# A change to a kernel

A Trainium2 kernel in Tile. Each change is traced through the code before it is run; then its result is given, and at the end why.

## The inputs

From the reference program:

~~~python
D_MODEL = 1024
BATCH = 1
SEQ = 256
DEPTH = 2
CHUNK = 64
Q_BLOCK = 128
MEM_LEN = 256
ROPE_THETA = 10000.0
NORM_EPS = 1e-6
D_FF = 2816
DIFF_HEADS = 4
DIFF_HEAD_DIM = 64
DIFF_V_DIM = 2 * DIFF_HEAD_DIM
SB_HEADS = 8
SB_HEAD_DIM = 64
A_QK_WIDTH = 2 * DIFF_HEADS * DIFF_HEAD_DIM
A_V_WIDTH = DIFF_HEADS * DIFF_V_DIM
B_WIDTH = SB_HEADS * SB_HEAD_DIM
AB_SPLITS = (A_QK_WIDTH, 2 * A_QK_WIDTH, 2 * A_QK_WIDTH + A_V_WIDTH,
             2 * A_QK_WIDTH + A_V_WIDTH + B_WIDTH, 2 * A_QK_WIDTH + A_V_WIDTH + 2 * B_WIDTH)
AB_IN_WIDTH = 2 * A_QK_WIDTH + A_V_WIDTH + 3 * B_WIDTH
AB_MIX_WIDTH = A_V_WIDTH + B_WIDTH
MLA_HEADS = 16
MLA_Q_RANK = 512
MLA_KV_RANK = 256
MLA_NOPE_DIM = 64
MLA_ROPE_DIM = 32
MLA_V_DIM = 64
MLA_QK_DIM = MLA_NOPE_DIM + MLA_ROPE_DIM
XM_HEADS = 4
XM_HEAD_DIM = 128
XM_WIDTH = XM_HEADS * XM_HEAD_DIM
N_EVEN = (DEPTH + 1) // 2
N_ODD = DEPTH // 2
kernel_name = 'hybrid_diff_stickbreak_mla_macaron'
~~~

The reference program's inputs, by name, type and shape:

~~~text
x: float32 [1, 256, 1024]
mem: float32 [1, 256, 1024]
ffn_norm: float32 [2, 2, 1024]
ffn_w_gate: float32 [2, 2, 1024, 2816]
ffn_w_up: float32 [2, 2, 1024, 2816]
ffn_w_down: float32 [2, 2, 2816, 1024]
mix_norm: float32 [2, 1024]
ab_w_in: float32 [1, 1024, 3072]
ab_w_out: float32 [1, 1024, 1024]
diff_q_norm: float32 [1, 64]
diff_k_norm: float32 [1, 64]
diff_lambda_q1: float32 [1, 64]
diff_lambda_k1: float32 [1, 64]
diff_lambda_q2: float32 [1, 64]
diff_lambda_k2: float32 [1, 64]
diff_subln: float32 [1, 128]
mla_w_dq: float32 [1, 1024, 512]
mla_q_norm: float32 [1, 512]
mla_w_uq: float32 [1, 512, 1536]
mla_w_dkv: float32 [1, 1024, 288]
mla_kv_norm: float32 [1, 256]
mla_w_ukv: float32 [1, 256, 2048]
mla_qk_norm_q: float32 [1, 96]
mla_qk_norm_k: float32 [1, 96]
mla_w_o: float32 [1, 1024, 1024]
xm_norm: float32 [2, 1024]
xm_mem_norm: float32 [2, 1024]
xm_w_q: float32 [2, 1024, 512]
xm_w_kv: float32 [2, 1024, 1024]
xm_q_norm: float32 [2, 128]
xm_k_norm: float32 [2, 128]
xm_w_o: float32 [2, 512, 1024]
~~~

## The kernel

This version passes the check below. Parts that the changes do not touch are left out, as marked.

~~~python
import math
from collections import defaultdict
from contextlib import ExitStack, contextmanager
import numpy as np
import concourse.bass as bass
import concourse.tile as tile
from concourse import mybir
from concourse._compat import with_exitstack
F32 = mybir.dt.float32
F32R = mybir.dt.float32r
I32 = mybir.dt.int32
AF = mybir.ActivationFunctionType
ALU = mybir.AluOpType
AX = mybir.AxisListType
PSUM = bass.MemoryType.PSUM
P = 128
S = 256
D = 1024
KT = D // P
DFF = 2816
FT = DFF // P
EPS = 1e-6
LAMBDA_INIT = 0.8 - 0.6 * math.exp(-0.3 * 0)
ROPE_THETA = 10000.0
FF_GROUPS = ((0, 8), (8, 8), (16, 6))
G_FFN, G_MIX, G_XM, G_MEM = 0, 32, 48, 64
G_XQ, G_XK, G_SUB, G_CQ, G_CKV, G_MQ, G_MK = 80, 82, 84, 85, 89, 91, 92
NG = 93
R_DQ, R_DK, R_LQ1, R_LK1, R_LQ2, R_LK2, R_MQ, R_MK = 0, 64, 128, 192, 256, 320, 384, 480
NR = 576
C_ID, C_CA, C_SA, C_CM, C_SM, C_TRI, C_MQ, C_MK = 0, 128, 256, 384, 448, 512, 640, 768
NC_ = 1024
SLOTS_FFN = (10, 22)
FIRST = ("gate", 0, 0, 0)
SPLIT = 256
SPLIT_MIX = 512
DSTEP = 512
POOL_OF = {}
LOOK = 2
RAW = 2
BANKS = {"mm": 3, "s": 2, "t": 2, "o": 1}
WTIME = 4.41
SLOTS_MLA = (29, 11)
AB_ORDER = ('ka', 'qa', 'vb', 'va', 'k0', 'k1', 'v0')
T_ORDER = (0, 1)
KRAW = True
PREADD = True
EST_X0 = {'scale': 3.59, 'rq': 1.14, 'psd': 1.46, 'sp': 2.8, 'p1': 4.06, 'p2': 0, 'o': 1.32, 'src': 8.83}
EST_X1 = {'scale': 2.31, 'rq': 1.14, 'psd': 1.46, 'sp': 2.8, 'p1': 3.39, 'p2': 0.0, 'o': 1.18, 'src': 8.83}
EST_AB = {'b': 1.33, 'va': 1.47, 'rot': 14.92, 'st1': 6.44, 'st2': 0.14, 'z': 1.55, 'sto': 2.4, 'src': 0.79, 'T': 0.74, 'sp': 3.0, 'pc': 8.7, 'pcT': 1.4, 'po': 4.35, 'oa': 8.7, 'srco': 1.25}
PRIO_MLA = [1, 2, 4.2, 3.9, 4.4, 2.3]
PRIO_AB = [1, 6.1, 4.1, 6.9, 6.9, 0.5]
EST_MLA = {'latd': 1.52, 'scale': 11.0, 'r': 1.8, 'kr': 4.06, 'pk': 2.4, 'pv': 1.23, 'v': 1.73, 'k': 6.43, 'kT': 0.9, 'q': 7.82, 'qT': 2.38, 'cs': 3.11, 'sp': 6.25, 'p1': 3.36, 'p2': 0.68, 'p3': 0.75, 'o': 0.58, 'src': 0.8}
MLA_ORDER = (('k', 0), ('kv', 0), ('kv', 1), ('q', 0), ('q', 1), ('k', 1), ('q', 2), ('q', 3), ('v', 0))
HL = 3
COLUMNS = 28
X_AT = (COLUMNS, 0) + 7 * (COLUMNS,)
W_COLUMNS = {"ka": 28, "qa": 28, "va": 28, "vb": 28, "memk0": 28, "memv0": 28, "memk1": 28, "memv1": 28,
             "uq": 28, "ukv": 28, "qb": 56, "kb": 56}
SLOTS_MIX = (29, 11)
MEM_AT = (2, 4, 6, 8)
def _cols(w, c0, c1):
    k = w.shape[0] // P
    return w[:, c0:c1].reshape(k, P, c1 - c0).transpose(1, 0, 2).reshape(P, k * (c1 - c0))
def _halves(w, c0):
    return np.concatenate([_cols(w, c0, c0 + P), _cols(w, c0 + P, c0 + 2 * P)], 1)
def _plan():
    plan = []
    def add(key, width, fn):
        plan.append((key, width, fn))
    def ffn(l, j):
        for f in range(FT // 2):
            for nm in ("gate", "up"):
                cut = _halves if (nm, l, j, f) != FIRST else lambda w, c0: _cols(w, c0, c0 + 256)
                add((nm, l, j, f), 2048,
                    lambda a, nm=nm, f=f, cut=cut: cut(a["ffn_w_" + nm][l, j], f * 256))
        for dp in range(4):
            for g0, gn in FF_GROUPS:
                add(("down", l, j, dp, g0), gn * 256,
                    lambda a, dp=dp, g0=g0, gn=gn: _cols(
                        a["ffn_w_down"][l, j][g0 * P:(g0 + gn) * P], dp * 256, dp * 256 + 256))
    def simple(key, name, i, n, width=256):
        for c in range(n):
            add((key, c), 2048, lambda a, c=c: _cols(a[name][i], c * width, c * width + width))
    def halves(key, name, i, n, o=0):
        for c in range(n):
            add((key, c), 2048, lambda a, c=c: _halves(a[name][i], o + c * 256))
    def memkv(l, kind, cs=(0, 1)):
        for c in cs:
            c0 = c * 256 + (512 if kind == "v" else 0)
            add((f"mem{kind}{l}", c), 2048, lambda a, c0=c0: _cols(a["xm_w_kv"][l], c0, c0 + 256))
    ffn(0, 0)
    for key, c0 in (("qb", 1536), ("kb", 2048), *((k, {"vb": 2560, "qa": 0, "ka": 512, "va": 1024}.get(k)) for k in AB_ORDER)):
        if c0 is None:
            memkv(0, key[0], (int(key[1]),))
            continue
# ... lines 97 to 110 left out
    def ukv(a, hf):
        w = a["mla_w_ukv"][0].reshape(256, 16, 2, 64)[:, hf * 8:hf * 8 + 8]
        return _cols(w.transpose(0, 2, 1, 3).reshape(256, 1024), 0, 1024)
    for kind, i in MLA_ORDER:
        if kind == "v":
            memkv(1, "v", (i,))
        elif kind == "k":
            add(("memk1", i), 2048, lambda a, i=i: _cols(a["xm_w_kv"][1], i * 256, i * 256 + 256))
        elif kind == "kv":
            add(("ukv", i), 2048, lambda a, i=i: ukv(a, i))
        else:
# ... lines 122 to 129 left out
def trunk_kernel(ctx, tc, wflat, xT_d, xtok_d, memT_d, memtok_d, gains_d, rows_d, cst_d, out_d):
    nc = tc.nc
    V, A, PE, G = nc.vector, nc.scalar, nc.tensor, nc.gpsimd
    wpool = ctx.enter_context(tc.tile_pool(name="w", bufs=1))
    cpool = ctx.enter_context(tc.tile_pool(name="c", bufs=1))
    apool = ctx.enter_context(tc.tile_pool(name="a", bufs=1))
    ppool = ctx.enter_context(tc.tile_pool(name="p", bufs=1, space=PSUM))
    uid = [0]
    def nm(s):
        uid[0] += 1
        return f"{s}_{uid[0]}"
    def T(tag, shape, bufs, dt=F32, pool=apool):
        return pool.tile(shape, dt, tag=tag, bufs=bufs, name=nm(tag))
    ar = {}
    @contextmanager
    def arena(n32, n32r):
        with tc.tile_pool(name=nm("ar"), bufs=1) as pool:
            ar["f"] = [pool.tile([P, 512], F32, name=nm("slotf")) for _ in range(n32)]
            ar["rows"] = pool.tile([P, n32r * 512 + 64], F32R, name=nm("slotr"))
            ar["r"] = [ar["rows"][:, COLUMNS + i * 512:COLUMNS + (i + 1) * 512] for i in range(n32r)]
            ar["own"] = {}
            yield
            assert not ar["own"]
    def alloc(key):
        t = ar[key].pop(0)
        ar["own"][id(t)] = (key, t)
        return t
    def al():
        return alloc("f")
    def alr():
        return alloc("r")
    def rel(*ts):
        for t in ts:
            key, t = ar["own"].pop(id(t))
            ar[key].append(t)
    def sm():
        return T("sm", [P, 16], 24)
    def sl():
        return T("sl", [P, 16], 24)
    def ps_(tag):
        return T(tag, [P, 512], BANKS[tag], pool=ppool)
    plan = [(k, w) for k, w, _ in _plan()]
    index = {k: i for i, (k, _) in enumerate(plan)}
    offs, o = [], 0
    for _, w in plan:
# ... lines 175 to 178 left out
    def buffers(i):
        key, w = plan[i]
        small = w <= 256
        sfx, width = ("s", 256) if small else ("", 2048)
        raw = T("wr" + sfx, [P, width], 1 if small else RAW, F32, wpool)
        if small:
            return (raw, *(T(n + sfx, [P, width], 1, F32R, wpool) for n in ("wh", "wl")))
        o = W_COLUMNS.get(key[0], 0)
        return (raw, *(T(n, [P, width + 64], HL, F32R, wpool)[:, o:o + width] for n in ("wh", "wl")))
    def issue(i):
        raw, hi, lo = buffers(i)
        w = plan[i][1]
        name = plan[i][0][0] if isinstance(plan[i][0], tuple) else plan[i][0]
        step = SPLIT if name in ("gate", "up", "down") else SPLIT_MIX
        np_ = 0 if name in ("gate", "up", "down") else POOL_OF.get(name, 512)
        dstep = w if name in ("gate", "up", "down") else DSTEP
        src = wflat[offs[i]:offs[i] + P * w].rearrange("(p w) -> p w", p=P)
        for a in range(0, w, step):
            if a % dstep == 0:
                b = min(a + dstep, w)
                nc.sync.dma_start(raw[:, a:b], src[:, a:b])
            b = min(a + step, w)
            A.copy(hi[:, a:b], raw[:, a:b])
            e = G if a >= w - np_ else V
            e.tensor_tensor(out=lo[:, a:b], in0=raw[:, a:b], in1=hi[:, a:b].bitcast(F32), op=ALU.subtract)
        loaded[i] = (hi, lo)
    first = []
    pin = tc.keep_in_program_order
    def issue_part(i, h, n):
        if h == 0:
            first[:] = buffers(i)
            loaded[i] = tuple(first[1:])
            issued[0] = i + 1
        raw, hi, lo = first
        w = plan[i][1]
        a0, a1 = h * (w // n), (h + 1) * (w // n)
        nc.sync.dma_start(raw[:, a0:a1], wflat[offs[i]:offs[i] + P * w].rearrange("(p w) -> p w", p=P)[:, a0:a1])
        return lambda: split_part(raw, hi, lo, a0, a1)
    def split_part(raw, hi, lo, a0, a1):
        for a in range(a0, a1, SPLIT):
            pin(A.copy(hi[:, a:a + SPLIT], raw[:, a:a + SPLIT]))
            pin(V.tensor_tensor(out=lo[:, a:a + SPLIT], in0=raw[:, a:a + SPLIT],
                                in1=hi[:, a:a + SPLIT].bitcast(F32), op=ALU.subtract))
    def weight(key, n):
        i = index[key]
        while issued[0] <= min(i + LOOK, len(plan) - 1):
            issue(issued[0])
            issued[0] += 1
        hi, lo = loaded.pop(i)
        w = plan[i][1]
        return (hi[:, :w].rearrange("p (k n) -> p k n", n=n), lo[:, :w].rearrange("p (k n) -> p k n", n=n))
    def mm3(out, a, b, first, last, **kw):
        PE.matmul(out, a[0], b[0], start=first, stop=False, **kw)
        PE.matmul(out, a[0], b[1], start=False, stop=False, **kw)
        PE.matmul(out, a[1], b[0], start=False, stop=last, **kw)
        spend(3 * 0.109 * b[0].shape[-1] / 256)
    x = cpool.tile([P, KT, S], F32, name="x")
    gains = cpool.tile([P, 96], F32, name="gains")
    small = cpool.tile([P, 32], F32, name="small")
    nc.sync.dma_start(x[:, 0:2, :], xT_d[:, 0:2, :])
    A.preload_act_table_set("silu_and_others")
    cst = cpool.tile([P, 512], F32, name="cst")
    ident = cst[:, C_ID:C_ID + P]
    ones = cpool.tile([P, P], F32, name="ones")
    G.memset(ones, 1.0)
    nones = cpool.tile([P, P], F32, name="nones")
    G.memset(nones, -1.0)
    pw = ps_("o")
    for _ in range(13):
        PE.matmul(pw[:, 0:P], ones, ones, start=True, stop=True)
    mhalf = small[:, 0:8]
    G.memset(mhalf, -0.5)
    def gcol(c):
        return gains[:, c:c + 1]
    mq = cpool.tile([P, P], F32R, name="mq")
    mk = cpool.tile([P, S], F32R, name="mk")
    def mask(sp, t, b, n):
        w = P if t == 0 else S
        PE.matmul(sp.rearrange("p (a b) -> p a b", b=w)[:, :, w - 64:w], mq[b:b + n], mk[b:b + n, 0:512 * 64 // w],
                  start=True, stop=False, skip_group_check=True)
    tabs = {}
    ntri = cpool.tile([P, P], F32R, name="ntri")
    gqk, gsub, nlam, lam = small[:, 8:9], small[:, 9:10], small[:, 10:11], small[:, 12:16]
    def setup():
        rows_a, rows_b = al(), al()
        nc.sync.dma_start(rows_a[:, 0:384], rows_d[:, 0:384])
        nc.sync.dma_start(rows_b[:, 0:192], rows_d[:, 384:576])
        def rows(c0, w):
            return rows_a[:, c0:c0 + w] if c0 < 384 else rows_b[:, c0 - 384:c0 - 384 + w]
        for dst, c0, w in ((mq, C_MQ, P), (mk, C_MK, S), (ntri, C_TRI, P)):
            tmp = al()
            nc.sync.dma_start(tmp[:, :w], cst_d[:, c0:c0 + w])
            V.tensor_copy(dst, tmp[:, :w])
            rel(tmp)
        def rope_tables(name, c_cos, c_sin, r_gain, d):
            h = d // 2
            ta = cpool.tile([P, 2, d], F32, name=name + "a")
            tb = cpool.tile([P, 2, d], F32, name=name + "b")
            cs = cst[:, c_cos:c_cos + 2 * d].rearrange("p (t d) -> p t d", d=d)
            sn = cst[:, c_sin:c_sin + 2 * d].rearrange("p (t d) -> p t d", d=d)
            g = rows(r_gain, d).unsqueeze(1).to_broadcast([P, 2, d])
            G.tensor_tensor(out=ta, in0=cs, in1=g, op=ALU.mult)
            G.tensor_tensor(out=tb[:, :, 0:h], in0=sn[:, :, 0:h], in1=g[:, :, h:d], op=ALU.mult)
            G.tensor_tensor(out=tb[:, :, h:d], in0=sn[:, :, h:d], in1=g[:, :, 0:h], op=ALU.mult)
            return ta, tb
        tabs["dq"] = rope_tables("dq", C_CA, C_SA, R_DQ, 64)
        tabs["dk"] = rope_tables("dk", C_CA, C_SA, R_DK, 64)
        tabs["mq"] = rope_tables("mq", C_CM, C_SM, R_MQ + 64, 32)
        tabs["mk"] = rope_tables("mk", C_CM, C_SM, R_MK + 64, 32)
        V.memset(gqk, 1.0)
        V.tensor_tensor(out=gqk[0:64], in0=gcol(G_MQ)[0:64], in1=gcol(G_MK)[0:64], op=ALU.mult)
        V.tensor_scalar(out=gsub, in0=gcol(G_SUB), scalar1=1.0 - LAMBDA_INIT, scalar2=None, op0=ALU.mult)
        lt = al()
        V.tensor_tensor(out=lt[:, 0:64], in0=rows(R_LQ1, 64), in1=rows(R_LK1, 64), op=ALU.mult)
        V.tensor_tensor(out=lt[:, 64:128], in0=rows(R_LQ2, 64), in1=rows(R_LK2, 64), op=ALU.mult)
        V.tensor_reduce(out=lam[:, 0:2], in_=lt[:, 0:128].rearrange("p (a b) -> p a b", b=64), axis=AX.X, op=ALU.add)
        rel(lt, rows_a, rows_b)
    def lambda_of():
        pin(A.activation(lam[:, 2:4], lam[:, 0:2], AF.Exp))
        V.tensor_tensor(out=nlam, in0=lam[:, 3:4], in1=lam[:, 2:3], op=ALU.subtract)
        V.tensor_scalar(out=nlam, in0=nlam, scalar1=-LAMBDA_INIT, scalar2=None, op0=ALU.add)
# ... lines 300 to 305 left out
    INF = float("inf")
    def spend(n):
        od.cost += n
    def take(tag):
        ps = ps_(tag)
        i = min(range(len(od.bank[tag])), key=lambda i: od.bank[tag][i])
        od.bank[tag][i] = INF
        od.own[id(ps)] = (tag, i, ps)
        return ps
    def drop(ps, dur):
        tag, i, _ = od.own.pop(id(ps))
        od.pend.append((lambda t, tag=tag, i=i: od.bank[tag].__setitem__(i, t), dur))
    def signal(ev, dur):
        od.pend.append((lambda t, ev=ev: setattr(ev, "t", t), dur))
    def spawn(prio, gen):
        t = Order()
        t.gen, t.prio, t.seq = gen, prio, len(od.all)
        od.all.append(t)
        t.req = next(gen)
        t.ready = od.now + od.cost + t.req.get("lat", 0.0)
        od.live.append(t)
    def start_of(t):
        s = t.ready
        for k, v in t.req.items():
            if k == "after":
                for e in v:
                    s = max(s, INF if e.t is None else e.t)
            elif k == "w":
                s = max(s, weight_ready(v))
            elif k in od.bank and v:
                s = max(s, sorted(od.bank[k])[v - 1])
        return s
    def weight_ready(key):
        i = index[key]
        for j in range(len(od.wready), i + 1):
            free = od.wfree.get(j - HL, 0.0 if j - HL < od.w0 else INF)
            if free == INF:
                return INF
            od.wready.append(max(od.wready[j - 1], free) + WTIME)
        return od.wready[i]
    def run(first, tasks):
# ... lines 347 to 369 left out
        assert not od.own
    def rsqrt(v, n, dst=None):
        y = (dst or sm())[:, :n]
        G.tensor_tensor(out=y, in0=v, in1=mhalf[:, 0:n], op=ALU.pow)
        return y
    def colsum(items, get):
        ps = get("t")
        for c, blocks in enumerate(items):
            for k, b in enumerate(blocks):
                PE.matmul(ps[:, 2 * c:2 * c + 2], b, ones[:, 0:2], start=k == 0, stop=k == len(blocks) - 1)
                spend(0.22)
        return ps, ps[:, 0:2 * len(items):2]
    def split(hi, lo, src, g):
        return (A.activation(hi, src, AF.Identity, scale=g),
                V.scalar_tensor_tensor(out=lo, in0=src, scalar=g, in1=hi.bitcast(F32), op0=ALU.mult,
                                       op1=ALU.subtract))
    def split1(hi, lo, src):
        A.copy(hi, src)
        V.tensor_tensor(out=lo, in0=src, in1=hi.bitcast(F32), op=ALU.subtract)
    def rpair():
        return alr(), alr()
    class State:
        pass
    st = State()
    parts = [cpool.tile([P, KT * S + 64], F32R, name="x" + h) for h in "hl"]
    x_at = list(X_AT)
    def begin_phase():
        st.at = x_at.pop(0)
        st.nxt = [None] * KT
        st.acc = None
    def finish_dt(dt, gc, ps=None, factor=1.0):
        xd = x[:, dt, :]
        if ps is not None:
            with tc.high_priority():
                V.scalar_tensor_tensor(out=xd, in0=ps, scalar=factor, in1=xd, op0=ALU.mult, op1=ALU.add)
        if gc is None:
            nc.sync.dma_start(out_d[:, dt, :], xd)
            return
        h, l = (z[:, st.at + dt * S:st.at + dt * S + S] for z in parts)
        st.nxt[dt] = (h, l)
        if ps is None:
            return split(h, l, xd, gcol(gc + dt))
        with tc.high_priority():
            split(h, l, xd, gcol(gc + dt))
        def square(dst):
            A.activation(dst, xd, AF.Square)
        if st.acc is None:
            st.acc = T("acc", [P, S], 2)
            square(st.acc)
        else:
            sq = T("sq", [P, S], 2)
            square(sq)
            G.tensor_tensor(out=st.acc, in0=st.acc, in1=sq, op=ALU.add)
    def finish_phase(need_rb):
        st.xg = st.nxt
        acc = st.acc
        st.rs, st.var = sl()[:, 0:2], sl()[:, 0:2]
        st.rb = T("rb", [P, S], 1) if need_rb else None
        def norm(get=ps_):
            ps, cs = colsum([[acc[:, t * P:(t + 1) * P]] for t in range(2)], get)
            v = st.var
            with tc.high_priority():
                V.tensor_scalar(out=v, in0=cs, scalar1=1.0 / D, scalar2=EPS, op0=ALU.mult, op1=ALU.add)
                rsqrt(v, 2, st.rs)
            return ps
        st.todo = [norm] + ([spread] if need_rb else [])
    def spread(get=ps_):
        dg = al()
        with tc.high_priority():
            for t in range(2):
                V.tensor_scalar(out=dg[:, t * P:(t + 1) * P], in0=ident, scalar1=st.rs[:, t:t + 1],
                                scalar2=None, op0=ALU.mult)
        ps = get("t")
        PE.matmul(ps[:, 0:S], ones, dg[:, 0:S], start=True, stop=True)
        spend(0.43)
        A.copy(st.rb, ps[:, 0:S])
        rel(dg)
        return ps
    def tick(n=1):
        for _ in range(n):
            if st.todo:
                st.todo.pop(0)()
    def norm_task(ev):
        rs, rb = ev["rs"], ev["rb"]
        todo = list(st.todo)
        yield dict(t=1, lat=5.0)
        drop(todo[0](take), 0.6)
        signal(rs, 1.6)
        if len(todo) > 1:
            yield dict(t=1, after=[rs], lat=4.0)
            drop(todo[1](take), 0.8)
            signal(rb, 1.0)
    def latent_scale(cs, n, dim, var, extra=1.0):
        per = n // 2
        e = sm()[:, 0:2]
        V.tensor_scalar(out=e, in0=var, scalar1=EPS / extra ** 2, scalar2=None, op0=ALU.mult)
        v = sm()[:, :n]
        for t in range(2):
            V.tensor_scalar(out=v[:, t * per:(t + 1) * per], in0=cs[:, t * per:(t + 1) * per],
                            scalar1=1.0 / (dim * extra ** 2), scalar2=e[:, t:t + 1], op0=ALU.mult, op1=ALU.add)
        return rsqrt(v, n, sl())
    def fm_first(xg):
        w = weight(FIRST, P)
        ps = ps_("mm")
        for k in range(KT):
            for j in range(2):
                mm3(ps[:, j * S:(j + 1) * S], (w[0][:, k * 2 + j, :], w[1][:, k * 2 + j, :]),
                    xg[k], k == j == 0, k == KT - 1, skip_group_check=True)
        return ps
    EARLY = [(j, k) for j in range(2) for k in range(KT - 3)] + [(j, k) for k in range(KT - 3, KT) for j in range(2)]
    PLAIN = [(j, k) for j in range(2) for k in range(KT)]
    def fm(w, xg, between=None, order=PLAIN):
        ps = ps_("mm")
        for j, k in order:
            if (j, k) == (1, 0) and between:
                between()
            mm3(ps[:, j * S:(j + 1) * S], (w[0][:, j * KT + k, :], w[1][:, j * KT + k, :]),
                xg[k], j == k == 0 if order is EARLY else k == 0, k == KT - 1, skip_group_check=order is EARLY)
        return ps
    def fm_g(key, xg, order=PLAIN):
        yield dict(w=key, mm=1)
        w = weight(key, P)
        ps = take("mm")
        for i, (j, k) in enumerate(order):
            mm3(ps[:, j * S:(j + 1) * S], (w[0][:, j * KT + k, :], w[1][:, j * KT + k, :]),
                xg[k], j == k == 0 if order is EARLY else k == 0, k == KT - 1, skip_group_check=order is EARLY)
            if i % 4 == 3 and i < 2 * KT - 1:
                yield {}
        done(key)
        return ps
    def tm_g(key, xg):
        yield dict(w=key, mm=1)
        w = weight(key, 256)
        ps = take("mm")
        for t in range(2):
            for k in range(KT):
                a = tuple(z[:, t * P:(t + 1) * P] for z in xg[k])
                mm3(ps[:, t * S:(t + 1) * S], a, (w[0][:, k, :], w[1][:, k, :]), k == 0, k == KT - 1)
                if k % 4 == 3 and (t, k) != (1, KT - 1):
                    yield {}
        done(key)
        return ps
    def done(key):
        i = index[key]
        od.pend.append((lambda t: od.wfree.__setitem__(i, t), 0.0))
    def after(events, fn):
        yield dict(after=events)
        fn()
    def out_g(keyf, nchunk, groups, gc):
        begin_phase()
        per = KT // nchunk
        ws, left, pss = {}, {c: per for c in range(nchunk)}, {}
        def part(dt, g):
            _, src, rows_ = groups[g]
            w = ws[dt // per]
            j = dt % per
            for i, k in enumerate(rows_):
                mm3(pss[dt][:, 0:S], (w[0][:, k, j * P:(j + 1) * P], w[1][:, k, j * P:(j + 1) * P]),
                    src[i], g == 0 and i == 0, g == len(groups) - 1 and i == len(rows_) - 1)
            if g == len(groups) - 1:
                left[dt // per] -= 1
                if not left[dt // per]:
                    done(keyf(dt // per))
                ps = pss.pop(dt)
                finish_dt(dt, gc, ps[:, 0:S])
                drop(ps, 0.8)
        nw = BANKS["mm"]
        for win in [tuple(range(nw))] + [(dt,) for dt in range(nw, KT)]:
            for g, (ev, _, _) in enumerate(groups):
                for dt in win:
                    yield dict(after=[ev], w=keyf(dt // per), mm=int(g == 0))
                    if dt // per not in ws:
                        ws[dt // per] = weight(keyf(dt // per), per * P)
                    if g == 0:
                        pss[dt] = take("mm")
                    part(dt, g)
    def ffn(l, j, gc, need_rb, mem=None):
        xg, rb = st.xg, st.rb
        rbb = rb.unsqueeze(1).to_broadcast([P, 2, S])
        hs, tiles = [], []
        ahead = None
        for f in range(FT // 2):
            pg = (fm_first(xg) if ("gate", l, j, f) == FIRST else
                  ahead or fm(weight(("gate", l, j, f), P), xg, order=PLAIN if f else EARLY))
            ahead = None
            if f == 0:
                if l == j == 0:
                    pu = fm(weight(("up", l, j, f), P), xg)
                    ahead = fm(weight(("gate", l, j, 1), P), xg, tick)
                    setup()
                else:
                    tick()
                    pu = fm(weight(("up", l, j, f), P), xg)
                    tick()
            t = al()
            V.tensor_tensor(out=t.rearrange("p (a b) -> p a b", b=S), in0=pg.rearrange("p (a b) -> p a b", b=S),
                            in1=rbb, op=ALU.mult)
            s = al()
            A.activation(s, t, AF.Silu)
            rel(t)
            if f:
                pu = fm(weight(("up", l, j, f), P), xg)
            u = al()
            V.tensor_tensor(out=u.rearrange("p (a b) -> p a b", b=S), in0=pu.rearrange("p (a b) -> p a b", b=S),
                            in1=rbb, op=ALU.mult)
            V.tensor_tensor(out=u, in0=u, in1=s, op=ALU.mult)
            hh, hl = rpair()
            split1(hh, hl, u)
            rel(u, s)
            tiles += [hh, hl]
            for q in range(2):
                hs.append((hh[:, q * S:(q + 1) * S], hl[:, q * S:(q + 1) * S]))
            if mem is not None and f in MEM_AT:
                mem_gain(mem, MEM_AT.index(f))
        begin_phase()
        for dp in range(4):
            pss = [ps_("mm"), ps_("mm")]
            for g0, gn in FF_GROUPS:
                w = weight(("down", l, j, dp, g0), 256)
                for q in range(2):
                    for i in range(gn):
                        k = g0 + i
                        mm3(pss[q][:, 0:S], (w[0][:, i, q * P:(q + 1) * P], w[1][:, i, q * P:(q + 1) * P]),
                            hs[k], k == 0, k == FT - 1)
            for q in range(2):
                finish_dt(dp * 2 + q, gc, pss[q][:, 0:S], 0.5)
        rel(*tiles)
        if gc is not None:
            finish_phase(need_rb)
    def softmax(sps, w, rq_cols, norm=True, rq=None):
        n = len(rq_cols)
        nb, sums = sm(), sm()
        V.tensor_reduce(out=nb[:, 0:n], in_=sps.rearrange("p (a b) -> p a b", b=w), axis=AX.X, op=ALU.max,
                        negate=True)
        if rq is not None:
            V.tensor_tensor(out=nb[:, 0:n], in0=nb[:, 0:n], in1=rq, op=ALU.mult)
        else:
# ... lines 607 to 609 left out
        for i, r in enumerate(rq_cols):
            A.activation(p[:, i * w:(i + 1) * w], sps[:, i * w:(i + 1) * w], AF.Exp, bias=nb[:, i:i + 1],
                         scale=r, accum_out=sums[:, i:i + 1])
        V.reciprocal(out=sums[:, 0:n], in_=sums[:, 0:n])
        if norm:
# ... lines 615 to 618 left out
    def transpose4(srcs, rows_=P):
        ps = take("t")
        for i, s in enumerate(srcs):
            PE.transpose(ps[0:rows_, i * P:(i + 1) * P], s, ident)
            spend(0.11)
        return ps
    def evac(dst, src, i):
        if i % 2:
            A.copy(dst, src)
        else:
            V.tensor_copy(dst, src)
    memstate = {}
    mem_rows = cpool.tile([P, 8 * 512], F32R, name="mem")
    mem_hl = [mem_rows[:, i * 512:(i + 1) * 512] for i in range(8)]
    memstate["rs"], msum = small[:, 16:18], small[:, 20:24]
    def mem_gain(l, q):
        raw = al()
        nc.sync.dma_start(raw.rearrange("p (a b) -> p a b", b=S), memT_d[:, 2 * q:2 * q + 2, :])
        h, lo = mem_hl[2 * q:2 * q + 2]
        if q == 0:
# ... lines 639 to 646 left out
        mt = al()
        nc.sync.dma_start(mt, memtok_d[:, q // 2, (q % 2) * 512:(q % 2 + 1) * 512])
        A.activation(mt, mt, AF.Square, accum_out=msum[:, q:q + 1])
        rel(mt)
        if q == 3:
            v = sm()[:, 0:2]
            V.tensor_reduce(out=v, in_=msum.rearrange("p (a b) -> p a b", b=2), axis=AX.X, op=ALU.add)
            V.tensor_scalar(out=v, in0=v, scalar1=1.0 / D, scalar2=EPS, op0=ALU.mult, op1=ALU.add)
            rsqrt(v, 2, memstate["rs"])
    def mem_k(l, c, events):
        ps = yield from tm_g((f"memk{l}", c), memstate["x"])
        rm = memstate["rs"]
        def norm():
            yield dict(after=events)
# ... lines 661 to 665 left out
            G.tensor_tensor(out=sq, in0=k, in1=k, op=ALU.mult)
            v = sm()[:, 0:4]
            V.tensor_reduce(out=v, in_=sq.rearrange("p (a b) -> p a b", b=P), axis=AX.X, op=ALU.add)
            V.tensor_scalar(out=v, in0=v, scalar1=1.0 / P, scalar2=EPS, op0=ALU.mult, op1=ALU.add)
            r = rsqrt(v, 4)
            k3 = k.rearrange("p (a b) -> p a b", b=P)
            V.tensor_tensor(out=k3, in0=k3, in1=r.unsqueeze(2).to_broadcast([P, 4, P]), op=ALU.mult)
# ... lines 673 to 681 left out
    def mem_v(l, c, vts, event, events):
        ps = yield from tm_g((f"memv{l}", c), memstate["x"])
        rm = memstate["rs"]
        for t in range(2):
            A.activation(vts[t][:, c * S:(c + 1) * S], ps[:, t * S:(t + 1) * S], AF.Identity,
                         scale=rm[:, t:t + 1])
        drop(ps, 1.2)
        signal(event, 1.2)
        done_v.add((f"memv{l}", c))
    def cross(l, gc):
        EST_X = (EST_X0, EST_X1)[l]
        xg = st.xg
        ev = defaultdict(Event)
        rm, rqs, qts, srcs = memstate["rs"], {}, {}, [[], []]
        vts = memstate.pop("v", None) or [al(), al()]
        def scale(c, sq):
            yield dict(t=1, lat=EST_X['scale'], after=[ev["rs"]])
            ps, cs = colsum([[sq[:, j * S + t * P:j * S + (t + 1) * P]] for t in range(2) for j in range(2)], take)
            rqs[c] = latent_scale(cs, 4, P, st.var, P ** -0.5)
            rel(sq)
            drop(ps, 0.8)
            signal(ev["rq", c], EST_X['rq'])
        def products():
            for c in range(2):
                ps = yield from fm_g((f"xq{l}", c), xg, PLAIN if c else EARLY)
                q = al()
                A.activation(q, ps, AF.Identity, scale=gcol(G_XQ + l))
                sq = al()
                A.activation(sq, ps, AF.Square)
                drop(ps, EST_X['psd'])
                qts[c] = q
# ... lines 713 to 771 left out
        V.tensor_tensor(out=d3, in0=s3, in1=ta[:, t, :].unsqueeze(1).to_broadcast([P, nh, d]), op=ALU.mult)
        V.tensor_tensor(out=d3, in0=d3, in1=tmp, op=ALU.add)
        rel(tm_)
    def mixer_ab(gc):
        xg, rs, rb = st.xg, st.rs, st.rb
        ev = defaultdict(Event)
        bT = {"qb": {}, "kb": {}}
# ... lines 779 to 782 left out
        def add_src(i, hh, hl):
            tiles.extend([hh, hl])
            srcs[i] += [(hh[:, j * S:(j + 1) * S], hl[:, j * S:(j + 1) * S]) for j in range(2)]
        def products():
            for key in ("qb", "kb"):
                for c in range(2):
                    ps = yield from fm_g((key, c), xg, EARLY if (key, c) == ("qb", 0) else PLAIN)
                    if (key, c) == ("qb", 0):
                        tc.keep_in_program_order(A.preload_act_table_set("natural_log_exp_and_others"))
                        lambda_of()
                    def evac_b(key=key, c=c, ps=ps):
                        d = al()
                        V.scalar_tensor_tensor(out=d.rearrange("p (a b) -> p a b", b=S),
                                               in0=ps.rearrange("p (a b) -> p a b", b=S),
                                               scalar=0.125 if key == "qb" else 1.0,
                                               in1=rb.unsqueeze(1).to_broadcast([P, 2, S]),
                                               op0=ALU.mult, op1=ALU.mult)
                        bT[key][c] = d
                        drop(ps, 0.9)
                        signal(ev[key, c], EST_AB['b'])
                    spawn(0, after([ev["rb"]], evac_b))
            for key in AB_ORDER:
# ... lines 805 to 812 left out
                for c in range(2):
                    ps = yield from tm_g((key, c), xg)
                    if dst is None and c == 0:
                        raw[key] = [al(), al()]
                    for t in range(2):
                        A.activation((dst or raw[key])[t][:, c * S:(c + 1) * S], ps[:, t * S:(t + 1) * S],
                                     AF.Identity, scale=rs[:, t:t + 1])
                    drop(ps, 1.2)
                    signal(ev[key, c], EST_AB['va'])
                if dst is None:
                    rotate(key)
            yield from out_g(lambda c: ("ab_o", c), 4,
                             [(ev["src", i], srcs[i], (r, r + 1)) for i, r in enumerate((4, 6, 0, 2))], gc)
        def rotate(key):
            tab = tabs["dq" if key == "qa" else "dk"]
            r = sl()
            for t in range(2):
                sq = al()
                A.activation(sq, raw[key][t], AF.Square)
                v = sm()[:, 0:8]
                V.tensor_reduce(out=v, in_=sq.rearrange("p (a b) -> p a b", b=64), axis=AX.X, op=ALU.add)
# ... lines 834 to 848 left out
        def strict(z):
            dg = z.rearrange("p (a b) -> p a b", b=S)[:, :, 0:P]
            G.affine_select(out=dg, in_=dg, pattern=[[0, 2], [1, P]], compare_op=ALU.is_gt, fill=0.0,
                            base=0, channel_multiplier=-1)
# ... lines 853 to 909 left out
        def turn(key):
            qkT[key] = []
            for g in range(2):
                yield dict(t=1, after=[ev[key]])
                pt = transpose4([rot[key][t][:, (2 * g + j) * P:(2 * g + j + 1) * P]
                                 for j in range(2) for t in range(2)])
                d = al()
                evac(d, pt, g)
                qkT[key].append(d)
                drop(pt, 0.9)
                signal(ev[key + "T", g], EST_AB['T'])
            rel(*rot[key])
        def head(key, n, t0, t1):
            c0 = ((n // 2) % 2) * S
            b = (n % 2) * 64
            return qkT[key][n // 4][b:b + 64, c0 + t0:c0 + t1]
# ... lines 926 to 993 left out
        def turn_o(g):
            yield dict(t=1, after=[ev["oa", t] for t in range(2)])
            pt = transpose4([oa[t][:, (2 * g + j) * P:(2 * g + j + 1) * P] for j in range(2) for t in range(2)])
            hh, hl = rpair()
            split(hh, hl, pt, gsub)
            add_src(2 + g, hh, hl)
            drop(pt, 1.4)
            signal(ev["src", 2 + g], EST_AB['srco'])
# ... lines 1002 to 1008 left out
    def mixer_mla(gc):
        xg, rs = st.xg, st.rs
        ev = defaultdict(Event)
        tiles, srcs = [], [[] for _ in range(4)]
# ... lines 1013 to 1016 left out
        def latent(key, gc0, ps):
            pairs, sqs = lat[key]
            hh, hl = lat_rows.pop(0), lat_rows.pop(0)
            for j in range(2):
                sl_ = slice(j * S, (j + 1) * S)
                split(hh[:, sl_], hl[:, sl_], ps[:, sl_], gcol(gc0 + j))
                pairs.append((hh[:, sl_], hl[:, sl_]))
            sq = al()
            A.activation(sq, ps, AF.Square)
            sqs.append(sq)
            drop(ps, EST_MLA['latd'])
        def scale(key, dim):
            yield dict(t=1, lat=EST_MLA['scale'], after=[ev["rs"]])
            sqs = lat[key][1]
            if PREADD:
# ... lines 1032 to 1035 left out
            else:
                ps, cs = colsum([[q[:, j * S + t * P:j * S + (t + 1) * P] for q in sqs for j in range(2)]
                                 for t in range(2)], take)
            rl[key] = latent_scale(cs, 2, dim, st.var)
            rel(*sqs)
            drop(ps, 0.8)
            signal(ev["r" + key], EST_MLA['r'])
        def shared_key(krT):
            yield dict(t=1, lat=EST_MLA['kr'], after=[ev["rs"]])
            pt = take("t")
            for t in range(2):
                PE.transpose(pt[:, t * 32:(t + 1) * 32], krT[0:32, t * P:(t + 1) * P], ident[0:32, 0:32])
            spend(0.1)
            kr = kk["kr"] = al()
            for t in range(2):
                A.activation(kr[:, t * 32:(t + 1) * 32], pt[:, t * 32:(t + 1) * 32], AF.Identity, scale=rs[:, t:t + 1])
            drop(pt, 0.8)
            sq = al()
            A.activation(sq[:, 0:64], kr[:, 0:64], AF.Square)
            ssr = kk["ssr"] = sl()[:, 0:2]
            V.tensor_reduce(out=ssr, in_=sq[:, 0:64].rearrange("p (a b) -> p a b", b=32), axis=AX.X, op=ALU.add)
            V.tensor_scalar(out=ssr, in0=ssr, scalar1=1.0 / 96, scalar2=EPS, op0=ALU.mult, op1=ALU.add)
            for t in range(2):
                rope_full(kr[:, t * 32:(t + 1) * 32], kr[:, 64 + t * 32:64 + (t + 1) * 32], tabs["mk"], t, 1)
            rel(krT, sq)
            signal(ev["kr"], 1.5)
        def keys(hf, t, pk, pv):
# ... lines 1063 to 1066 left out
            sq, kraw, v = al(), al(), al()
            A.activation(sq, pk, AF.Square, scale=rc[:, t:t + 1])
            if KRAW:
                A.activation(kraw, pk, AF.Identity, scale=rc[:, t:t + 1])
# ... lines 1071 to 1073 left out
            vt[hf].append(v)
            vv = sm()[:, 0:8]
            V.tensor_reduce(out=vv, in_=sq.rearrange("p (a b) -> p a b", b=64), axis=AX.X, op=ALU.add)
            V.tensor_scalar(out=vv, in0=vv, scalar1=1.0 / 96, scalar2=kk["ssr"][:, t:t + 1], op0=ALU.mult, op1=ALU.add)
            rel(sq)
            r = rsqrt(vv, 8)
            kz = [al(), al()]
            kf[hf].append(kz)
            if KRAW:
                rk, ksrc = r, kraw
            else:
                rk, ksrc = sm()[:, 0:8], pk
                G.tensor_scalar(out=rk, in0=r, scalar1=rc[:, t:t + 1], scalar2=None, op0=ALU.mult)
            for a in range(2):
# ... lines 1088 to 1111 left out
        def queries(n, t, ps):
# ... lines 1113 to 1119 left out
            sq = al()
            A.activation(sq[:, 0:384], z[:, 0:384], AF.Square)
            v = sm()[:, 0:4]
            V.tensor_reduce(out=v, in_=sq[:, 0:384].rearrange("p (a b) -> p a b", b=96), axis=AX.X, op=ALU.add)
            V.tensor_scalar(out=v, in0=v, scalar1=96 * EPS, scalar2=None, op0=ALU.add)
            rsqrt(v, 4, rqs[n][:, t * 4:(t + 1) * 4])
            qr = z[:, 0:384].rearrange("p (a b) -> p a b", b=96)[:, :, 64:96]
            tmp = al()
# ... lines 1128 to 1138 left out
        def products():
            ps = yield from fm_g("ckv", xg, EARLY)
            tc.keep_in_program_order(A.preload_act_table_set("natural_log_exp_and_others"))
            latent("ckv", G_CKV, ps)
            spawn(0, scale("ckv", 256))
            yield dict(w="kr", mm=1)
            w = weight("kr", 32)
            ps = take("mm")
            for k in range(KT):
                mm3(ps[0:32, 0:S], (w[0][:, k, :], w[1][:, k, :]), xg[k], k == 0, k == KT - 1)
            done("kr")
            krT = al()
# ... lines 1151 to 1153 left out
            for c in range(2):
                ps = yield from fm_g(("dq", c), xg)
                latent("cq", G_CQ + 2 * c, ps)
            spawn(0, scale("cq", 512))
# ... lines 1158 to 1162 left out
        def mem_product(c):
            yield from mem_k(1, c, [])
        def mem_values(c):
            if c == 0:
                memstate["v"] = [al(), al()]
            yield from mem_v(1, c, memstate["v"], Event(), [])
        def kv_product(hf):
            yield dict(w=("ukv", hf))
            w = weight(("ukv", hf), 1024)
            for t in range(2):
                yield dict(mm=2)
                pk, pv = take("mm"), take("mm")
                for pz, c0 in ((pk, 0), (pv, 512)):
                    for k in range(2):
# ... lines 1177 to 1182 left out
        def q_product(n):
            yield dict(w=("uq", n))
            w = weight(("uq", n), 384)
            for t in range(2):
                yield dict(mm=1)
                ps = take("mm")
                for k in range(4):
                    mm3(ps[:, 0:384], tuple(z[:, t * P:(t + 1) * P] for z in lat["cq"][0][k]),
                        (w[0][:, k, :], w[1][:, k, :]), k == 0, k == 3)
                spawn(0, queries(n, t, ps))
            done(("uq", n))
# ... lines 1194 to 1238 left out
            yield dict(o=1, lat=EST_MLA["o"], after=[ev["v", hf, t] for t in range(2)])
            po = take("o")
            for g in range(2):
                for kt in range(2):
                    for j in range(2):
                        h = 2 * g + j
                        hv = (c * 4 + h) * 64
                        PE.matmul(po[j * 64:j * 64 + 64, g * S + kt * P:(g + 1) * S], vt[hf][kt][:, hv:hv + 64],
                                  pT[2][:, h * P:(h + 1) * P] if kt else pT[g][:, j * S:(j + 1) * S],
                                  start=kt == 0, stop=kt == 1, skip_group_check=True)
            spend(1.6)
            rel(*pT)
            hh, hl = rpair()
            split1(hh, hl, po)
            tiles.extend([hh, hl])
            srcs[n] += [(hh[:, j * S:(j + 1) * S], hl[:, j * S:(j + 1) * S]) for j in range(2)]
            drop(po, 1.3)
            signal(ev["src", n], EST_MLA["src"])
            if c == 1:
                rel(*vt[hf], *kT[hf])
        run("ckv", [(0, norm_task(ev))] + [(PRIO_MLA[n], attend(n)) for n in range(4)]
            + [(PRIO_MLA[4 + hf], turn_k(hf)) for hf in range(2)] + [(9, products())])
        rel(kk["kr"], *tiles)
        finish_phase(False)
    ctx.enter_context(tc.manual_schedule(engines={mybir.EngineType.PE}))
    with arena(*SLOTS_FFN):
        begin_phase()
        for h in range(4):
            if h:
                nc.sync.dma_start(x[:, 2 * h:2 * h + 2, :], xT_d[:, 2 * h:2 * h + 2, :])
            split_w = issue_part(0, h, 4)
            if h == 0:
                nc.sync.dma_start(gains[:, 0:NG], gains_d)
            for dt in (2 * h, 2 * h + 1):
                for made in finish_dt(dt, G_FFN):
                    pin(made)
            split_w()
        for h in range(2):
            issue_part(1, h, 2)()
        st.xg = st.nxt
        st.rs, st.var, st.rb = sl()[:, 0:2], sl()[:, 0:2], T("rb", [P, S], 1)
        ss = sm()
        for q in range(4):
            xt = al()
            nc.sync.dma_start(xt, xtok_d[:, q // 2, (q % 2) * 512:(q % 2 + 1) * 512])
            A.activation(xt, xt, AF.Square, accum_out=ss[:, q:q + 1])
            rel(xt)
        nc.sync.dma_start(cst, cst_d[:, 0:512])
        V.tensor_reduce(out=st.var, in_=ss[:, 0:4].rearrange("p (a b) -> p a b", b=2), axis=AX.X, op=ALU.add)
        V.tensor_scalar(out=st.var, in0=st.var, scalar1=1.0 / D, scalar2=EPS, op0=ALU.mult, op1=ALU.add)
        rsqrt(st.var, 2, st.rs)
        st.todo = [spread]
        ffn(0, 0, G_MIX, True, 0)
    with arena(*SLOTS_MIX):
        mixer_ab(G_XM)
        cross(0, G_FFN + 8)
    with arena(*SLOTS_FFN):
        ffn(0, 1, G_FFN + 16, True)
        ffn(1, 0, G_MIX + 8, False, 1)
    with arena(*SLOTS_MLA):
        mixer_mla(G_XM + 8)
        cross(1, G_FFN + 24)
    with arena(*SLOTS_FFN):
        ffn(1, 1, None, False)
def _constants():
    c = np.zeros((P, NC_), np.float32)
    c[:, C_ID:C_ID + P] = np.eye(P)
    j, k = np.arange(P)[:, None], np.arange(P)[None, :]
    c[:, C_TRI:C_TRI + P] = np.where(j >= k, -1.0, 0.0)
    for d, cc, cs in ((64, C_CA, C_SA), (32, C_CM, C_SM)):
        inv = (1.0 / (np.float32(ROPE_THETA) ** (np.arange(0, d, 2, dtype=np.float32) / np.float32(d)))).astype(np.float32)
        ang = (np.arange(S, dtype=np.float32)[:, None] * inv[None, :]).astype(np.float32)
        cos, sin = np.cos(ang), np.sin(ang)
        for t in range(2):
            r = slice(t * P, (t + 1) * P)
            c[:, cc + t * d:cc + (t + 1) * d] = np.concatenate([cos[r], cos[r]], 1)
            c[:, cs + t * d:cs + (t + 1) * d] = np.concatenate([-sin[r], sin[r]], 1)
    for row in (0, 64):
# ... lines 1317 to 1319 left out
def _pack(a):
# ... lines 1321 to 1323 left out
    for _, w, fn in plan:
        flat[o:o + P * w].reshape(P, w)[...] = fn(a)
        o += P * w
    g = np.zeros((P, NG), np.float32)
    def put(c0, v):
        v = v.reshape(-1, P)
        g[:, c0:c0 + v.shape[0]] = v.T
# ... lines 1331 to 1345 left out
    def feat(m):
        return np.ascontiguousarray(m.reshape(S, KT, P).transpose(2, 1, 0))
    def tok(m):
        return np.ascontiguousarray(m.reshape(2, P, D).transpose(1, 0, 2))
    return {"wflat": flat, "xT": feat(a["x"][0]), "xtok": tok(a["x"][0]), "memT": feat(a["mem"][0]),
            "memtok": tok(a["mem"][0]), "gains": g, "rows": rows, "cst": _constants()}
def kernel(**inputs):
    import concourse.bacc as _bacc
# ... lines 1354 to 1356 left out
    args = [nc.dram_tensor(n, v.shape, mybir.dt.from_np(v.dtype), kind="ExternalInput").ap()
            for n, v in arrays.items()]
    out = nc.dram_tensor("out", (P, KT, S), F32, kind="ExternalOutput").ap()
    with tile.TileContext(nc) as tc:
        trunk_kernel(tc, *args, out)
    r = _run(nc, [arrays], core_ids=[0])
# ... lines 1363 to 1365 left out
~~~

## The check

Each version is built for the chip and then run in the instruction-level simulator with its race detector on. The run must end, and the outputs must be finite and agree with the reference within bounds. A version can fail by a data race, a semaphore race, a deadlock, NaN or inf, wrong values, a read of memory that it has not written, or a refusal by the build. The simulator fills memory that was never written with NaN and refuses most reads of bytes that still belong to an earlier tile. Tile gives a tile its slot at its first write; tiles of one tag take their slots in the order in which the code first writes them, while other ready work may be reordered; a deadlock over slots is found when the kernel is built.

## Change 1, to the kernel above

~~~diff
--- before.py
+++ after.py
@@ -204,14 +204,13 @@
         loaded[i] = (hi, lo)
     first = []
     pin = tc.keep_in_program_order
-    def issue_part(i, h, n):
-        if h == 0:
+    def issue_part(i, a0, a1):
+        if a0 == 0:
             first[:] = buffers(i)
             loaded[i] = tuple(first[1:])
             issued[0] = i + 1
         raw, hi, lo = first
         w = plan[i][1]
-        a0, a1 = h * (w // n), (h + 1) * (w // n)
         nc.sync.dma_start(raw[:, a0:a1], wflat[offs[i]:offs[i] + P * w].rearrange("(p w) -> p w", p=P)[:, a0:a1])
         return lambda: split_part(raw, hi, lo, a0, a1)
     def split_part(raw, hi, lo, a0, a1):
@@ -235,7 +234,8 @@
     x = cpool.tile([P, KT, S], F32, name="x")
     gains = cpool.tile([P, 96], F32, name="gains")
     small = cpool.tile([P, 32], F32, name="small")
-    nc.sync.dma_start(x[:, 0:2, :], xT_d[:, 0:2, :])
+    nc.scalar.dma_start(gains[:, 0:NG], gains_d)
+    nc.sync.dma_start(x[:, 0:1, :], xT_d[:, 0:1, :])
     A.preload_act_table_set("silu_and_others")
     cst = cpool.tile([P, 512], F32, name="cst")
     ident = cst[:, C_ID:C_ID + P]
@@ -244,7 +244,7 @@
     nones = cpool.tile([P, P], F32, name="nones")
     G.memset(nones, -1.0)
     pw = ps_("o")
-    for _ in range(13):
+    for _ in range(10):
         PE.matmul(pw[:, 0:P], ones, ones, start=True, stop=True)
     mhalf = small[:, 0:8]
     G.memset(mhalf, -0.5)
@@ -261,6 +261,7 @@
     gqk, gsub, nlam, lam = small[:, 8:9], small[:, 9:10], small[:, 10:11], small[:, 12:16]
     def setup():
         rows_a, rows_b = al(), al()
+        nc.sync.dma_start(cst[:, P:512], cst_d[:, P:512])
         nc.sync.dma_start(rows_a[:, 0:384], rows_d[:, 0:384])
         nc.sync.dma_start(rows_b[:, 0:192], rows_d[:, 384:576])
         def rows(c0, w):
@@ -478,8 +479,8 @@
         return ps
     EARLY = [(j, k) for j in range(2) for k in range(KT - 3)] + [(j, k) for k in range(KT - 3, KT) for j in range(2)]
     PLAIN = [(j, k) for j in range(2) for k in range(KT)]
-    def fm(w, xg, between=None, order=PLAIN):
-        ps = ps_("mm")
+    def fm(w, xg, between=None, order=PLAIN, tag="mm"):
+        ps = ps_(tag)
         for j, k in order:
             if (j, k) == (1, 0) and between:
                 between()
@@ -543,20 +544,40 @@
                     if g == 0:
                         pss[dt] = take("mm")
                     part(dt, g)
+    def first_norm():
+        ss = sm()
+        for q in range(4):
+            xt = al()
+            nc.sync.dma_start(xt, xtok_d[:, q // 2, (q % 2) * 512:(q % 2 + 1) * 512])
+            A.activation(xt, xt, AF.Square, accum_out=ss[:, q:q + 1])
+            rel(xt)
+        nc.sync.dma_start(ident, cst_d[:, C_ID:C_ID + P])
+        with tc.high_priority():
+            V.tensor_reduce(out=st.var, in_=ss[:, 0:4].rearrange("p (a b) -> p a b", b=2), axis=AX.X, op=ALU.add)
+            V.tensor_scalar(out=st.var, in0=st.var, scalar1=1.0 / D, scalar2=EPS, op0=ALU.mult, op1=ALU.add)
+            rsqrt(st.var, 2, st.rs)
     def ffn(l, j, gc, need_rb, mem=None):
         xg, rb = st.xg, st.rb
         rbb = rb.unsqueeze(1).to_broadcast([P, 2, S])
         hs, tiles = [], []
         ahead = None
         for f in range(FT // 2):
-            pg = (fm_first(xg) if ("gate", l, j, f) == FIRST else
-                  ahead or fm(weight(("gate", l, j, f), P), xg, order=PLAIN if f else EARLY))
+            first_ = l == j == 0
+            pu = None
+            if ahead and f:
+                pg, pu = ahead
+            elif first_ and f == 0:
+                pg = fm_first(xg)
+            else:
+                pg = fm(weight(("gate", l, j, f), P), xg, order=PLAIN if f else EARLY,
+                        tag="s" if first_ and f == 2 else "mm")
             ahead = None
             if f == 0:
-                if l == j == 0:
+                if first_:
+                    first_norm()
                     pu = fm(weight(("up", l, j, f), P), xg)
-                    ahead = fm(weight(("gate", l, j, 1), P), xg, tick)
-                    setup()
+                    ahead = (fm(weight(("gate", l, j, 1), P), xg),
+                             fm(weight(("up", l, j, 1), P), xg, tick, tag="s"))
                 else:
                     tick()
                     pu = fm(weight(("up", l, j, f), P), xg)
@@ -567,8 +588,10 @@
             s = al()
             A.activation(s, t, AF.Silu)
             rel(t)
-            if f:
+            if pu is None:
                 pu = fm(weight(("up", l, j, f), P), xg)
+            if first_ and f == 3:
+                setup()
             u = al()
             V.tensor_tensor(out=u.rearrange("p (a b) -> p a b", b=S), in0=pu.rearrange("p (a b) -> p a b", b=S),
                             in1=rbb, op=ALU.mult)
@@ -1263,30 +1286,18 @@
     ctx.enter_context(tc.manual_schedule(engines={mybir.EngineType.PE}))
     with arena(*SLOTS_FFN):
         begin_phase()
-        for h in range(4):
-            if h:
-                nc.sync.dma_start(x[:, 2 * h:2 * h + 2, :], xT_d[:, 2 * h:2 * h + 2, :])
-            split_w = issue_part(0, h, 4)
-            if h == 0:
-                nc.sync.dma_start(gains[:, 0:NG], gains_d)
-            for dt in (2 * h, 2 * h + 1):
+        for k0, k1 in ((0, 1), (1, 2), (2, 4), (4, 6), (6, 8)):
+            if k0:
+                nc.sync.dma_start(x[:, k0:k1, :], xT_d[:, k0:k1, :])
+            split_w = issue_part(0, k0 * 256, k1 * 256)
+            for dt in range(k0, k1):
                 for made in finish_dt(dt, G_FFN):
                     pin(made)
             split_w()
         for h in range(2):
-            issue_part(1, h, 2)()
+            issue_part(1, h * 1024, (h + 1) * 1024)()
         st.xg = st.nxt
         st.rs, st.var, st.rb = sl()[:, 0:2], sl()[:, 0:2], T("rb", [P, S], 1)
-        ss = sm()
-        for q in range(4):
-            xt = al()
-            nc.sync.dma_start(xt, xtok_d[:, q // 2, (q % 2) * 512:(q % 2 + 1) * 512])
-            A.activation(xt, xt, AF.Square, accum_out=ss[:, q:q + 1])
-            rel(xt)
-        nc.sync.dma_start(cst, cst_d[:, 0:512])
-        V.tensor_reduce(out=st.var, in_=ss[:, 0:4].rearrange("p (a b) -> p a b", b=2), axis=AX.X, op=ALU.add)
-        V.tensor_scalar(out=st.var, in0=st.var, scalar1=1.0 / D, scalar2=EPS, op0=ALU.mult, op1=ALU.add)
-        rsqrt(st.var, 2, st.rs)
         st.todo = [spread]
         ffn(0, 0, G_MIX, True, 0)
     with arena(*SLOTS_MIX):
~~~

### Trace

1. Hunks in order.
   - `issue_part(i, a0, a1)`: explicit column bounds; tags `wr`, `wh`, `wl`.
   - `gains` load moves to the scalar queue; the first `x` load shrinks to k-tile 0.
   - Warm-up matmuls on `pw` (tag "o") drop from 13 to 10.
   - `setup()` gains a DMA of `cst[:, P:512]`.
   - `fm` gains `tag`; PSUM tag "s" (2 banks) can be used besides "mm" (3).
   - `first_norm()` takes over the `xt` loop, loads only `ident`, and raises the priority of the statistics.
   - `ffn`: `ahead` becomes a (gate, up) pair; gate 2 uses "s"; `setup()` moves to f == 3.
   - Top level: five uneven x/weight chunks; the old statistics and the whole-`cst` load go.

2. Do the new chunks cover everything? Weight 0 pairs give 0–256, 256–512, 512–1024, 1024–1536, 1536–2048: total 2048, each a multiple of `SPLIT` = 256. `x` gets 0:1 early, then 1:2, 2:4, 4:6, 6:8 under `if k0:`, so all eight k-tiles arrive. FIRST is packed by `_cols(w, c0, c0 + 256)`, and `fm_first` reads columns `k * 2 + j` in units of 128, that is 256 columns per k. `a0 == 0` holds once for weight 0 and once for weight 1 (0–1024, 1024–2048), so `buffers` runs once for each. The lambda closes over its own call's `raw, hi, lo`, so the later `first[:] =` does not redirect it. `issued[0]` ends at 2, as before.

3. Is `gains` written before its first read? `nc.scalar.dma_start(gains[:, 0:NG], gains_d)` stands ahead of `finish_dt(dt, G_FFN)`, which reads `gcol(8 columns from 0)`. The Trainium skill's DMA engine page says that a DMA issued from ACT is hardware-generated, like one from SP, and a plain copy is legal there. It is a tracked tile dependency, so the activation waits for the data. The DMA waits for nothing itself, and the preload next to it on ACT produces no operand of it. The pinned chain on ACT is dt0, w 0–256, dt1, w 256–512, dt2, dt3, w 512–1024 and so on. Each pinned instruction waits only on loads that precede it in the code on the sync queue, so no cycle arises.

4. Removing three `pw` matmuls: `pw` is never read, and `ones` is still set by `G.memset(ones, 1.0)`. Nothing waits on the count.

5. Who writes `cst` before each read now? `spread` reads `ident` (columns 0–127); `first_norm` writes exactly those with `nc.sync.dma_start(ident, cst_d[:, C_ID:C_ID + P])`. The call `first_norm()` stands before the fm that carries `tick`, hence before `spread`. Columns 128–511 hold C_CA 128, C_SA 256, C_CM 384, C_SM 448 (64 wide, to 512). Their printed readers are the `rope_tables` calls, below the new DMA within `setup`. C_TRI, C_MQ and C_MK come through `tmp` straight from `cst_d`. The two loads are disjoint and complete.

6. Are `st.var`, `st.rs` and `st.rb` defined when `first_norm` and `spread` run? The line `st.rs, st.var, st.rb = ...` remains ahead of `ffn(0, 0, ...)`. `ss[:, 0:4]` is filled by four `accum_out` writes before the reduce reads it. `rsqrt` reads `mhalf[:, 0:2]`, set by an early memset. The four `xt` take arena slots one at a time and release them; 10 exist.

7. Is `rb` written before it is read? Todo is `[spread]`. `fm(weight(("up", l, j, 1), P), xg, tick, tag="s")` calls `tick` at (1, 0), so the copy into `st.rb` is in the code before f = 0's `V.tensor_tensor(out=t...)`. PE order is gate0, up0, gate1, the first half of up1, the spread matmul, then the second half of up1. Could the spread matmul be stuck? It needs `dg`, hence `rs`, hence ACT squares of DMA data and `ident`. None of those needs a later PE instruction. The interruption falls after (0, 7), when the j = 0 group is complete, so j = 1's start clearing the bits loses no partial sum; the spread uses another tag, "t".

8. Weight slots. Plan order is gate0, up0, gate1, up1, gate2, up2: indices 0 to 5. `weight(0)` issues 2, filling the third of HL = 3 slots. `weight(1)` issues 3 into weight 0's slot, whose matmuls are already in the code. `weight(2)` issues 4 after up0's matmuls; `weight(3)` issues 5 after gate1's. At f = 1 no weight is called, since both halves come from `ahead`. At f = 2 `weight(4)` issues 6 after up1's matmuls. The tuple evaluates gate1's fm fully before `weight(up1)`, so no slot is asked for while its reader is still unemitted. RAW slots pass by copies and subtracts that precede in the code. For gate, up and down `np_` is 0, so all the subtracts run on V; GpSimd's queue does not delay them.

9. PSUM occupancy. Before any evacuation pg0, pu0 and gate1 hold the three "mm" banks, up1 holds one "s", and the spread takes "t". Does a fourth "mm" get written before pg0 is read? At f = 0 `pu` is set, so `if pu is None` skips. At f = 1 `pg, pu = ahead`, no new tile. At f = 2 the gate takes the second "s" bank and up2 takes "mm", after pg0's reader in the code. At f = 3 the gate takes "mm" after pu0's reader and up3 after gate1's. Each wait is for an evacuation that stands earlier and needs only `rb`. A tile has one bank, so no two groups share bits. The mixers take "s" tiles later through the same tag; all ffn readers stand before them.

10. Branches in the other three ffn calls: `first_` is False and `ahead` None, so gate uses "mm" with EARLY at f = 0 and PLAIN later; at f = 0 the tick/up/tick path sets `pu`, at f > 0 `pu` is None and up is computed after Silu. That is the old flow. `setup` runs only when `first_ and f == 3`, f going 0 to 10.

11. `setup` at f == 3: what is held? `t` is released and `s` is live; `rows_a`, `rows_b` and one `tmp` or `lt` bring it to 4 of 10, plus nothing from `hh/hl`, which use the other key. Does anything before f = 3 need its products? The printed readers of `mq`, `mk`, `ntri`, `tabs`, `gqk`, `gsub`, `lam` lie in the mixers, after this ffn. `mem_gain(0, 0)` runs at f = 2, now ahead of `setup`. Its lines 639 to 646 are left out; the printed part reads `memT_d`, `memtok_d`, slices `mem_hl` and writes `msum` and, at q == 3, `memstate["rs"]`, none made by `setup`. `small` columns 8, 9, 12 and 13, written by `setup`, are disjoint from 16–23.

12. Weighing: every moved producer still precedes its readers, slot waits point backwards, and new operands are ordinary. The riskiest new access is up1 in the "s" bank with the spread inside it, while three "mm" banks wait for `rb`; it closes because `tick` at (1, 0) emits `spread` before any evacuation and that chain needs no later PE work. What remains uncertain is the unseen part of `mem_gain` and the scheduler's behaviour. A pass is expected.

Verdict before the run: it passes the check (chance of passing: 90 in 100).

### Result

The version passed the check. It also gave the right result on a Trainium2 chip.

## Why change 1 passed

A near version read memory that it had not written, or went out of bounds:

~~~text
RuntimeError: Attempt to read data for sbuf tensor rb_22_179 (id: 37) accessed memory that's uninitialized
~~~

From that version to this one:

~~~diff
--- before.py
+++ after.py
@@ -564,7 +564,12 @@
         for f in range(FT // 2):
             first_ = l == j == 0
-            pg = (fm_first(xg) if ("gate", l, j, f) == FIRST else
-                  ahead or fm(weight(("gate", l, j, f), P), xg, order=PLAIN if f else EARLY,
-                              tag="s" if first_ and f == 2 else "mm"))
+            pu = None
+            if ahead and f:
+                pg, pu = ahead
+            elif first_ and f == 0:
+                pg = fm_first(xg)
+            else:
+                pg = fm(weight(("gate", l, j, f), P), xg, order=PLAIN if f else EARLY,
+                        tag="s" if first_ and f == 2 else "mm")
             ahead = None
             if f == 0:
@@ -572,5 +577,6 @@
                     first_norm()
                     pu = fm(weight(("up", l, j, f), P), xg)
-                    ahead = fm(weight(("gate", l, j, 1), P), xg)
+                    ahead = (fm(weight(("gate", l, j, 1), P), xg),
+                             fm(weight(("up", l, j, 1), P), xg, tick, tag="s"))
                 else:
                     tick()
@@ -583,6 +589,6 @@
             A.activation(s, t, AF.Silu)
             rel(t)
-            if f:
-                pu = fm(weight(("up", l, j, f), P), xg, *((tick, PLAIN, "s") if first_ and f == 1 else ()))
+            if pu is None:
+                pu = fm(weight(("up", l, j, f), P), xg)
             if first_ and f == 3:
                 setup()
~~~

The riskiest point is `rb` in the first ffn. It is written once there, by `A.copy(st.rb, ps[:, 0:S])` in `spread`, and `spread` is emitted only by `tick`. The first reader is f = 0's `V.tensor_tensor(out=t...)` with `in1=rbb`. The deciding rule comes from the code: the call of `tick` must stand before that read, since a read with no earlier write in program order has nothing to wait for.

This version keeps it with `fm(weight(("up", l, j, 1), P), xg, tick, tag="s")`, evaluated inside `if f == 0:`. At `(j, k) == (1, 0)` `between()` runs `spread`, so the copy into `st.rb` precedes the read.

The near version built `ahead` as gate 1's `fm` with no `tick` and passed `tick` to up 1 under `if first_ and f == 1`. Trip f = 0 had by then emitted its multiply by `rbb`. The message names `rb_22_179` as uninitialized, which fits; it does not name the reader, likely that multiply. The kernel before the change was protected by `ahead = fm(weight(("gate", l, j, 1), P), xg, tick)`.

Running up 1 early needs a fourth bank before any evacuation; `tag="s"` supplies it, as "mm" has three.

The trace in hindsight. The forecast was right, and for the right cause: step 7 placed `tick` before f = 0's read of `rb`, and step 9 counted the banks that wait on it.

Step 3 is false in "waits only on loads that precede it in the code on the sync queue": the `gains` load that the activations need is on the scalar queue; it still precedes them.

Step 9 is false in "no two groups share bits": `fm` puts the j = 0 and j = 1 groups in one bank. In `PLAIN` order they run one after the other, as step 7 itself had noted for up 1; `fm_first`, and `fm` in `EARLY` order, interleave them but set `start` only on the bank's first matmul. So no sum is lost.

Step 11 leaned on the left-out part of `mem_gain`; the pass settles that doubt for this build, and the chip run gave the right result.

To carry over. When a callback that emits a tile's only write is moved to another matmul in an unrolled loop, check that the new call still stands in the code before the first trip's read of that tile.
